# A change to a kernel

A Trainium2 kernel in raw Bass. Each change is traced through the code before it is run; then its result is given, and at the end why.

## The inputs

From the reference program:

~~~python
D_MODEL = 2048
BATCH = 1
SEQ = 512
DEPTH = 1
GRID_W = 64
CTX_LEN = 256
Q_BLOCK = 128
HEAD_DIM = 128
BRANCH_W = 512
N_BRANCHES = 4
MIX_W = N_BRANCHES * BRANCH_W
A_HEADS = 4
A_KV_HEADS = 2
B_HEADS = 4
NA_KH = 8
NA_KW = 16
C_HEADS = 4
C_KV_HEADS = 2
WINDOW = 128
D_HEADS = 4
MLA_KV_RANK = 512
MLA_NOPE = 128
MLA_ROPE = 64
MLA_V = 128
MLA_QK = MLA_NOPE + MLA_ROPE
ROPE_THETA = 10000.0
EPS = 1e-6
IN_SPLITS = (
    A_HEADS * HEAD_DIM, A_KV_HEADS * HEAD_DIM, A_KV_HEADS * HEAD_DIM, BRANCH_W,
    B_HEADS * HEAD_DIM, B_HEADS * HEAD_DIM, B_HEADS * HEAD_DIM, BRANCH_W,
    C_HEADS * HEAD_DIM, C_KV_HEADS * HEAD_DIM, C_KV_HEADS * HEAD_DIM, BRANCH_W,
    D_HEADS * MLA_QK, MLA_KV_RANK, MLA_ROPE, BRANCH_W,
)
IN_COLS = sum(IN_SPLITS)
DEPTH_2 = 2
POOL_WINDOWS = (2, 4, 8, 16)
POOL_GROUPS = len(POOL_WINDOWS)
POOL_WIDTH = D_MODEL // 2
POOL_GC = POOL_WIDTH // POOL_GROUPS
DSA_HEADS = 16
DSA_HEAD_DIM = 64
DSA_WIDTH = DSA_HEADS * DSA_HEAD_DIM
def setup_inputs(seed=0):
    out = dict(first_inputs(seed))
    for name, value in second_inputs(seed + 1).items():
        if name != "x":
            out[name + "_2"] = value
    return out
def setup_inputs(seed=0):
    import zlib
    import numpy as np
    out = dict(_drawn_inputs(seed))
    spreads = {}
    factors = {'ctx': 4.438,
     'norm_g': 8.0,
     'b_ada': 8.0,
     'a_q_g': 8.0,
     'a_k_g': 8.0,
     'b_q_g': 8.0,
     'b_k_g': 8.0,
     'b_rpb': 8.0,
     'c_q_g': 8.0,
     'c_k_g': 8.0,
     'c_sink': 8.0,
     'd_q_g': 8.0,
     'd_k_g': 8.0,
     'd_kv_g': 8.0,
     'd_w_uk': 7.342,
     'even_norm_2': 4.371,
     'even_pool_scale_2': 8.0,
     'even_q_gain_2': 8.0,
     'even_k_gain_2': 8.0,
     'odd_norm_2': 8.0,
     'odd_q_gain_2': 8.0,
     'odd_k_gain_2': 8.0,
     'odd_sinks_2': 50.979}
    for name, (base, spread) in spreads.items():
        noise = np.random.default_rng([zlib.crc32(name.encode()), seed]).standard_normal(out[name].shape)
        drawn = base * np.exp(spread * noise) if base else spread * noise
        out[name] = jnp.asarray(drawn.astype(out[name].dtype))
    for name, factor in factors.items():
        out[name] = (out[name] * factor).astype(out[name].dtype)
    return out
~~~

## The kernel

This version passes the check below. Parts that the changes do not touch are left out, as marked.

~~~python
from contextlib import ExitStack
import numpy as np
import concourse.bass as bass
from concourse import mybir
F32 = mybir.dt.float32
F32R = mybir.dt.float32r
ALU = mybir.AluOpType
ACT = mybir.ActivationFunctionType
AX = mybir.AxisListType.X
P = 128
D = 2048
KT = D // P
HALF = KT // 2
SEQ, CTX = 512, 256
TOK = SEQ + CTX
QT = SEQ // P
EPS = 1e-6
NEG = -1e30
GRID_W = 64
# ... lines 20 to 30 left out
RPB_H, RPB_W = 15, 31
RPB_FLAT = 4 * RPB_H * RPB_W + 2 * GRID_W
# ... lines 33 to 45 left out
def shape_constants():
# ... lines 47 to 50 left out
    half = np.arange(P) // 64
# ... lines 52 to 56 left out
    row, col = (tok // GRID_W).astype(np.float32), (tok % GRID_W).astype(np.float32)
# ... lines 58 to 84 left out
    cs = np.clip(qc - 8, 0, GRID_W - 16)
# ... lines 86 to 91 left out
class Group:
    def __init__(self, kind, n=SEQ, gain=None, rotate=False, ones="ones", per=HEAD, dst=None, j=0, width=P,
                 layer=0):
        self.kind, self.n, self.gain, self.rotate, self.ones, self.per = kind, n, gain, rotate, ones, per
        self.dst, self.j, self.width, self.layer = dst, j, width, layer
        self.gate_cols, self.gate_after, self.fill, self.weights = (), 0, None, None
# ... lines 98 to 104 stand in the diff
    return [(0, min(n, 512))] + ([(512, n)] if n > 512 else [])
def keys(mixer, qt):
    return TOK if mixer != "c" else CTX + P * (3 if 0 < qt < QT - 1 else 2)
# ... lines 108 to 118 left out
def plan():
    count = dict(g=0, r=0, c=0, norm=0, stage=0, aux=0, rope=0, silu=0, copy=0, fp32=0)
    landed = [0, 0]
    raw_free, acc_free = [], []
    order = []
    def group(kind, w, col, **kw):
        G = Group(kind, **kw)
        G.js = G.j % 2
        G.split = kind not in ("kn", "vn")
        G.src = (w, col) if w else None
# ... lines 129 to 139 left out
        G.c, G.cs = count["c"], count["c"] % 2
        count["c"] += 1
        G.acc_free = acc_free[G.c - 2] if G.c >= 2 else None
        if kind in ("norm", "qn", "kn", "ckv"):
# ... lines 144 to 146 left out
        if kind in ("norm", "qn", "kn", "ckv", "plain"):
# ... lines 148 to 163 left out
        if kind in ("copy", "qr", "kr", "vn", "kn"):
            G.copy = count["copy"]
            count["copy"] += 1
# ... lines 167 to 177 stand in the diff
        G = Group(kind, gain=gain, dst=dst, j=j, layer=layer)
        G.js, G.src, G.phase = j % 2, (w, col), 2
        G.t, G.g, G.r, G.c = len(late), count["g"], count["r"], count["c"]
        G.rs, G.cs = G.r % 2, G.c % 2
        for n in "grc":
            count[n] += 1
        G.raw_free, G.acc_free = raw_free[G.r - 2], acc_free[G.c - 2]
        G.dmas = 3 if kind == "ikw" else 1
        landed[G.rs] += 16 * G.dmas
        G.landed = landed[G.rs]
        raw_free.append(("lo_done", 2 * G.g + 2))
        acc_free.append(("taken", G.t + 1))
        if kind in ("norm", "kvn"):
# ... lines 191 to 194 left out
        if kind in ("norm", "kvn", "silu", "plain", "ikw"):
# ... lines 196 to 198 left out
        G.hooks, G.rounds = hooks, rounds
# ... lines 200 to 204 left out
        groups[0].fill = kw.pop("fill", None)
        order.append(("run", dict(groups=groups, **kw)))
    def stage(name, **kw):
        order.append((name, dict(kw, total=dict(count))))
    def mixer(m, c0, heads_kv, rotate):
        q, k = f"{m}_q", f"{m}_k"
        keys = [group("norm", "w_in", c0 + 512 + P * j, n=TOK, gain=k, rotate=rotate, dst="K", j=j)
# ... lines 212 to 215 left out
        if m == "c":
            gs = keys + values()
            gs += queries()
            gs += [group("silu", "w_in", c0 + 512 + 2 * P * heads_kv + P * j, j=j, dst="GATE")
                   for j in range(4)]
            for s in range(8):
                gs[4 + s].gate_cols = (8 + 2 * s, 9 + 2 * s)
# ... lines 223 to 228 stand in the diff
        if m == "a":
            for s in range(4):
                gs[2 + s].gate_cols = (2 * s, 2 * s + 1)
                gs[2 + s].gate_after = 0
# ... lines 233 to 245 stand in the diff
    gs = [group("qr", "w_in", (q0 + 384 * p + 128, q0 + 384 * p + 320), j=p) for p in range(2)]
    gs2 = [group("qn", "w_in", q0 + 192 * h, gain="d_qn", j=h, dst="Q", rotate=h % 2 == 1) for h in range(4)]
    gs3 = [group("silu", "w_in", lat + 512 + 64 + P * j, j=j, dst="GATE") for j in range(4)]
    kn, vn, both = [], [], []
    for kind in ("kn", "kn", "vn", "kn", "vn", "kn", "vn", "vn", "vn", "vn"):
# ... lines 251 to 254 left out
        else:
            h = len(vn)
            vn.append(group("vn", None if h else "w_uv", 0, j=h))
            vn[h].weights = vn[0]
        both.append((kn if kind == "kn" else vn)[-1])
# ... lines 260 to 266 stand in the diff
    for j in range(8):
        after("iq", "even_w_in", E_IQ + P * j, j)
# ... lines 269 to 293 left out
    for G in late:
# ... lines 295 to 300 left out
DSA_UNITS = [(j, qt) for j in range(8) for qt in range(QT)]
# ... lines 302 to 312 left out
def build(nc, T, out):
    order, tail = plan()
    K1 = 1024
    base = 16512
    top = [0]
    def at(name, cols, off, dt=F32, rows=P):
        top[0] = max(top[0], off + 4 * cols)
        assert off + 4 * cols <= nc.sbuf_usable_end - base, name
        return nc.alloc_sbuf_tensor_at(name, [rows, cols], dt, offset=base + off)
# ... lines 322 to 339 left out
    SWAP_A, SWAP_D = const("swap_a_sb", P), const("swap_d_sb", P)
# ... lines 341 to 343 left out
    FOLD = const("fold_sb", 2)
# ... lines 345 to 351 left out
    Q, K = at("q_t", 4 * SEQ, 136 * K1), at("k_t", 4 * TOK, 144 * K1)
    V, VA = at("v_nat", 6 * 512, 156 * K1), at("v_nat_ac", 6 * 256, 150 * K1)
    GADA = [at(f"gate_ring{s}", KT * P, (156 + 8 * s) * K1) for s in range(2)]
    QR = at("q_rope", 2 * SEQ, 168 * K1)
    GATE = at("gate_t", 4 * SEQ, 172 * K1)
    PB = [at(f"p{s}", TOK, (180 + 3 * s) * K1) for s in range(2)]
    PTS = [at(f"p_t{s}", TOK, (186 + 3 * s) * K1) for s in range(2)]
    ON = [at(f"o_nat{s}", P, 192 * K1 + 512 * s) for s in range(2)]
    GROW = at("gate_rows", D, 180 * K1)
# ... lines 361 to 367 stand in the diff
    QRSQ = at("q_rope_sq", 2 * SEQ, 156 * K1)
    KR, KRSQ = at("k_rope", 2 * TOK, 0), at("k_rope_sq", TOK, 160 * K1)
# ... lines 370 to 388 left out
    PS = [at(f"pool_sum{s}", SEQ, (182 + 2 * s) * K1) for s in range(2)]
# ... lines 390 to 410 left out
    rpb_d = nc.dram_tensor("nbr_bias_dram", [GRID_W, RPB_FLAT], F32, kind="Internal").ap()
    with ExitStack() as ctx:
        ACC = ctx.enter_context(nc.psum_tensor("acc", [P, 2, 1024], F32))
        SSQ = ctx.enter_context(nc.psum_tensor("ssq", [P, 1024], F32))
        AUX = ctx.enter_context(nc.psum_tensor("aux", [P, 1024], F32))
        S = {n: ctx.enter_context(nc.semaphore(n)) for n in (
            "loaded", "loaded2", "nbr_spread", "dist_spread", "rb_in", "rb_mm", "rb_tab", "rb_stored", "x_saved", "xi0", "xi1", "xi2", "xi3", "xi4", "xi5", "xl0", "xl1", "xl2", "xl3", "o_spilled",
            "o_loaded", "raw0", "raw1", "ada0", "ada1", "ada2", "ada3", "ga0", "ga1", "nb0", "nb1", "tb0", "tb1",
            "tb2", "tb3", "out0", "out1", "rope_in", "pw_in", "tri_in",
            "x_squared", "x_root", "x_scaled", "x_turned", "x_out_dve", "x_out_act", "x_here", "x_total", "x_std", "cond_clear", "cond_ready",
            "ada_mm", "ada_row", "ada_turned", "ada_cols", "gate_mm", "gate_row", "gate_turned", "gate_taken",
# ... lines 422 to 433 left out
        def need(eng, name, value):
            if isinstance(value, int) and value <= 0:
                return
            eng.wait_ge(S[name], value)
        def release(eng, rule):
            if rule:
                need(eng, rule[0], rule[1])
# ... lines 441 to 459 left out
        for n, (name, G) in enumerate(flat):
# ... lines 461 to 465 left out
        for (n, G), (m, H) in zip(stream, stream[1:]):
# ... lines 467 to 469 left out
        for n, (name, item) in enumerate(order):
# ... lines 471 to 476 left out
        def walk(step, flush, stages):
            prev = prev2 = None
            for name, item in order:
# ... lines 480 to 486 left out
                gs = item["groups"]
# ... lines 488 to 495 left out
        def acc(G, n=None):
# ... lines 497 to 511 left out
        four = lambda b, t: tiles(X6, KT, TOK)[:, 4 * b:4 * b + 4, t * P:(t + 1) * P]
        bank = lambda b, n=512: ACC[:, b // 2, 512 * (b % 2):512 * (b % 2) + n]
# ... lines 514 to 519 stand in the diff
                   "copied": "copy", "stage_used": "stage", "staged": "stage"}
            for n in names:
                need(eng, n, total[key[n]] if n in key else total["g"] * 2)
        block = ctx.enter_context(nc.Block())
        @block.sync
        def _(sp):
            def start(item):
# ... lines 527 to 558 left out
                sp.dma_start(rpb_d, bass.AP(T["rpb"].tensor, 0, [[0, GRID_W], [1, RPB_FLAT]]))\
                  .then_inc(S["nbr_spread"], 16)
# ... lines 561 to 630 left out
        def _(act):
            A = nc.scalar
            def start(item):
# ... lines 634 to 652 left out
                def ada_row(chunk):
# ... lines 654 to 656 left out
                    A.activation(ktile(AROW, b, 512), AUX[:, 512 * b:512 * b + 512], ACT.Copy).then_inc(S["ada_row"], 1)
# ... lines 658 to 683 left out
            def cond(n):
                need(act, "cond_clear", n)
# ... lines 686 to 691 stand in the diff
                elif G.chore == "silu_a":
                    act.wait_ge(S["bias_taken"], 1)
                    act.wait_ge(S["raw_out"], 4)
                    for j in range(4):
                        g = ktile(GATE, j, SEQ)
                        A.activation(g, g, ACT.Silu, bias=BIAS[:, j:j + 1]).then_inc(S["gate_silu"], 1)
                elif G.chore == "load_b":
# ... lines 699 to 704 stand in the diff
                    for j in range(4):
                        g = ktile(GATE, j, SEQ)
                        A.activation(g, g, ACT.Silu, bias=BIAS[:, 4 + j:5 + j]).then_inc(S["gate_silu"], 1)
# ... lines 708 to 712 left out
            def post(G):
# ... lines 714 to 719 left out
                if k == "kn":
                    A.activation(SQ[:, 0:G.n], acc(G), ACT.Square).then_inc(S["staged"], 1)
                    A.activation(out_of(G), acc(G), ACT.Copy).then_inc(S["copied"], 1)
# ... lines 723 to 729 left out
                elif k == "silu":
                    if G.j == 0:
                        need(act, "o_spilled", 16 * (G.silu // 4 + 2))
                    A.activation(out_of(G), acc(G), ACT.Silu).then_inc(S["silu_done"], 1)
                elif k == "qr":
                    A.activation(ktile(QR, G.j, SEQ), acc(G), ACT.Copy)
                    A.activation(ktile(QRSQ, G.j, SEQ), acc(G), ACT.Square).then_inc(S["copied"], 1)
                elif k == "kr":
                    A.activation(KRR[:], acc(G), ACT.Copy)
                    A.activation(KRSQ[:], acc(G), ACT.Square).then_inc(S["copied"], 1)
                elif k == "vn":
                    A.activation(ktile(VD, G.j, 512), acc(G, 512), ACT.Copy).then_inc(S["copied"], 1)
# ... lines 742 to 752 left out
            def step(G, prev, prev2):
# ... lines 754 to 756 left out
                if prev is not None and prev.gate_cols and prev.gate_cols[1] % 4 == 3:
                    c = prev.gate_cols[1] // 4
                    act.wait_ge(S["gate_mm"], 4 * c + 4)
# ... lines 760 to 762 left out
                    A.activation(GROW[:, 512 * r:512 * r + 512], AUX[:, 512:1024], ACT.Copy).then_inc(S["gate_row"], 1)
# ... lines 764 to 770 left out
            def flush(prev, prev2):
                post(prev)
                if prev is not None and prev.gate_cols:
                    act.wait_ge(S["gate_mm"], 8 + KT)
                    A.activation(GROW[:, 3 * 512:], AUX[:, 512:1024], ACT.Copy).then_inc(S["gate_row"], 1)
                std(prev)
# ... lines 777 to 788 stand in the diff
                def exp(n):
                    u = U0 + n
                    nk = keys(m, n % 4)
# ... lines 792 to 798 stand in the diff
                        h = n // 4
                        need(act, "on_ready", u - 7)
# ... lines 801 to 804 left out
                if m == "a":
                    act.wait_ge(S["rb_stored"], 16)
                    act.dma_start(dsa_d, bass.AP(dt_d.tensor, 0, [[w, DSA_HEADS], [0, P], [1, NDIST]]))\
                       .then_inc(S["dist_spread"], 16)
# ... lines 809 to 819 stand in the diff
                    act.dma_start(tiles(OT, 12, SEQ), ot_d.rearrange("k p t -> p k t")).then_inc(S["o_loaded"], 16)
                    for half in range(2):
                        hi(tail[0], half)
                exp(0)
                for n in range(16):
                    u = U0 + n
                    nk = keys(m, n % 4)
                    act.wait_ge(S["t_ready"], u + 1)
                    need(act, "o_ready", u - 1)
                    A.activation(PTS[u % 2][:, 0:nk], SSQ[:, 0:nk], ACT.Copy).then_inc(S["pt_ready"], 1)
                    if n < 15:
                        exp(n + 1)
                    if m == "b" and n in (4, 8):
                        act.wait_ge(S["neg_ready"], U0 + n)
# ... lines 834 to 843 left out
                act.wait_ge(S["out_done"], U0 + 16)
# ... lines 845 to 849 left out
            def index(s):
                j, qt = IDX_UNITS[s]
                nk = P * (qt + 1)
# ... lines 853 to 857 left out
            def dsa(s):
                if 3 <= s < 35:
                    u = s - 3
                    nk = P * (DSA_UNITS[u][1] + 1)
# ... lines 862 to 868 left out
                if s < 32:
                    j, qt = DSA_UNITS[s]
                    nk = P * (qt + 1)
# ... lines 872 to 968 left out
        def _(pool):
            G_ = nc.gpsimd
            def start(item):
                G_.memset(CS[:], 0.0)
                G_.memset(EPS_T[:], EPS).then_inc(S["pool_link"], 1)
                blocks = item["blocks"]
                def full_sum(c):
                    pool.wait_ge(S["half_done"], 2 * blocks[4 + c].g + 2)
                    for k in range(4 * c, 4 * c + 4):
                        G_.tensor_tensor(lat(X6, k), lat(H1L, k).bitcast(F32), lat(H1H, k).bitcast(F32),
                                         ALU.add).then_inc(S["h_sum"], 1)
# ... lines 980 to 992 left out
            def side(G):
                if G is None:
                    return
                if G.kind == "norm" and G.rotate:
                    need(pool, "xn_done", G.norm + 1)
                    if G.n > SEQ:
                        G_.tensor_copy(out_of(G)[:, SEQ:G.n], XN1[:, SEQ:G.n])
                    G_.tensor_tensor(out_of(G)[:, 0:SEQ], XN1[:, 0:SEQ], cos, ALU.mult).then_inc(S["cos_done"], 1)
            def step(G, prev, prev2):
                if G.split:
# ... lines 1003 to 1006 left out
                    if G.next is not None:
                        lo(G.next, 0)
                side(prev)
# ... lines 1010 to 1025 stand in the diff
                    for k in range(12):
                        pool.wait_ge(S["o_hi"], k + 1)
                        G_.tensor_tensor(ktile(OTL, k, SEQ), ktile(OT, k, SEQ), h3(0, k).bitcast(F32),
                                         ALU.subtract).then_inc(S["o_lo"], 1)
                    return
                pool.wait_ge(S["out_done"], U0 + 16)
            def dsa(s):
                if 1 <= s <= 32:
                    u = s - 1
                    qt = DSA_UNITS[u][1]
                    nk, c = P * (qt + 1), 2 * (u % 8)
# ... lines 1037 to 1040 left out
            def swa(s):
                if 1 <= s <= 32:
# ... lines 1043 to 1045 left out
                    if tp == 0:
# ... lines 1047 to 1050 left out
                        both = p[:, :, 1, 0:256]
# ... lines 1052 to 1080 left out
        def _(dve):
# ... lines 1082 to 1177 left out
            def side(G):
                if G is None:
                    return
                if G.kind == "plain":
                    need(dve, "stage_used", G.stage + 1)
                    nt = G.n // P
                    dst = VA if G.width == 256 else V
                    Vv.tensor_copy(tiles(dst, nt, G.width)[:, :, G.j * P:(G.j + 1) * P], tiles(AUX, nt))\
                      .then_inc(S["aux_free"], 1)
            def norm(G):
# ... lines 1188 to 1196 left out
                if k == "norm" and G.rotate:
                    need(dve, "rope_done", G.rope)
                    Vv.scalar_tensor_tensor(out=XN[:, 0:G.n], in0=acc(G), scalar=gain(G), in1=RS, op0=ALU.mult,
                                            op1=ALU.mult).then_inc(S["xn_done"], 1)
                elif k == "norm":
                    Vv.scalar_tensor_tensor(out=out_of(G), in0=acc(G), scalar=gain(G), in1=RS, op0=ALU.mult,
                                            op1=ALU.mult).then_inc(S["xn_done"], 1)
                elif k in ("qn", "kn"):
# ... lines 1205 to 1207 left out
                    if k == "qn":
                        src = dst = ktile(QR, G.j // 2, SEQ)[rows]
                        g = COLS[rows, COL["d_qr"]:COL["d_qr"] + 1]
                    else:
                        src, dst = KRR[rows, :], ktile(KR, G.j // 2, TOK)[rows]
                        g = COLS[rows, COL["d_kr"]:COL["d_kr"] + 1]
                    Vv.scalar_tensor_tensor(out=dst, in0=src, scalar=g, in1=RS[rows, :], op0=ALU.mult,
                                            op1=ALU.mult).then_inc(S["xn_done"], 1)
                else:
# ... lines 1217 to 1220 left out
                    e.then_inc(S["xn_done"], 1)
            def rotate(G):
# ... lines 1223 to 1227 left out
                Vv.tensor_tensor(TMP, AUX[:, 0:SEQ], sin, ALU.mult).then_inc(S["aux_free"], 1)
                need(dve, "aux_free", G.aux + 1)
                if G.kind == "norm":
                    dst = out_of(G)[:, 0:SEQ]
                    need(dve, "cos_done", G.rope + 1)
                else:
                    dst = ktile(QR, G.j // 2, SEQ) if G.kind == "qn" else ktile(KR, G.j // 2, TOK)[:, 0:SEQ]
                    L.link(Vv.tensor_tensor(dst, dst, cos, ALU.mult))
                Vv.tensor_tensor(dst, dst, TMP, ALU.add).then_inc(S["rope_done"], 1)
                need(dve, "rope_done", G.rope + 1)
            def take_bias(r):
                dve.wait_ge(S["bias_turned"], r + 1)
                Vv.tensor_copy(BIAS[:, 4 * r:4 * r + 4].unsqueeze(2),
                               SSQ[:, 1000 + 8 * r:1008 + 8 * r].rearrange("p (j b) -> p j b", b=2)[:, :, 0:1])\
                  .then_inc(S["bias_taken"], 1)
            def step(G, prev, prev2):
                rotate(prev2)
                side(prev)
                norm(prev)
                if prev is not None and prev.fold is not None:
                    take_bias(prev.fold)
# ... lines 1249 to 1269 stand in the diff
                                     AUX[:, 640:640 + n].rearrange("p (g b) -> p g b", b=2),
                                     COLS[:, COL["b_ada"] + 2 * KT:COL["b_ada"] + 3 * KT].unsqueeze(2)
# ... lines 1272 to 1278 stand in the diff
                        Vv.tensor_reduce(NG[:, c:c + 1], s[:, 0:TOK], AX, ALU.max, negate=True)\
                          .then_inc(S["neg_ready"], 1)
                        return
                    need(dve, "t_ready", u - 1)
                    if m == "b":
                        dve.wait_ge(S["bias_ready"], h + 1)
                        a = (6 - 2 * qt) * GRID_W
                        L.link(masked_max(s[:, 0:SEQ], TB[h % 2][:, a:a + SEQ], pb[:, 0:SEQ], NEG, c, c))
                        lat, first = SEQ, NEG
# ... lines 1288 to 1295 left out
                def finish(n):
# ... lines 1297 to 1300 left out
                    Vv.tensor_tensor(o, AUX[:, 512:512 + P], g, ALU.mult).then_inc(S["out_done"], 1)
                def own_lo(h):
                    dve.wait_ge(S["od_hi"], h + 1)
                    Vv.tensor_tensor(ktile(OTL, 12 + h, SEQ), ktile(OT, 12 + h, SEQ), h3(0, 12 + h).bitcast(F32),
                                     ALU.subtract).then_inc(S["od_lo"], 1)
                maxima(0)
                for n in range(16):
                    u = U0 + n
# ... lines 1309 to 1314 stand in the diff
                        own_lo(n // 4 - 1)
                    dve.wait_ge(S["p_ready"], u + 1)
                    if m == "c":
                        L.link(Vv.tensor_tensor(SM[:, c:c + 1], SM[:, c:c + 1], ES[:, c:c + 1], ALU.add))
# ... lines 1319 to 1327 left out
                dve.wait_ge(S["out_done"], U0 + 16)
            def index(s):
                j, qt = IDX_UNITS[s]
                nk = P * (qt + 1)
# ... lines 1332 to 1374 left out
            def dsa(s):
# ... lines 1376 to 1386 left out
                if s < 32:
                    j, qt = DSA_UNITS[s]
                    nk = P * (qt + 1)
                    need(dve, "d_turned", 2 * (s - 4) + 2)
                    for half in range(2):
                        c, slot = 2 * (s % 8) + half, (2 * j + half) % 4
# ... lines 1393 to 1397 left out
                if 3 <= s < 35:
                    u = s - 3
                    nk = P * (DSA_UNITS[u][1] + 1)
# ... lines 1401 to 1590 left out
        def _(pe):
            M = nc.tensor
            def mm(out_, lhsT, rhs, start, stop):
                return M.matmul(out_, lhsT, rhs, start=start, stop=stop, skip_group_check=True)
# ... lines 1595 to 1602 left out
            def start(item):
# ... lines 1604 to 1622 left out
                def fold(chunk):
# ... lines 1624 to 1659 left out
            def first(G):
                if G is None:
                    return
                SQ, k = SQ1, G.kind
                if k in ("norm", "qn", "kn", "ckv"):
                    need(pe, "staged", G.stage + 1)
                    if k != "ckv" or G.j == 0:
                        need(pe, "std_done", G.norm)
                    if k == "kn":
                        need(pe, "copied", G.rope_keys.copy + 1)
                    for a, b in spans(G.n):
                        more = k in ("qn", "kn")
                        e = mm(SSQ[:, a:b], ONES[:], SQ[:, a:b], k != "ckv" or G.j == 0,
                               (G.j == 3) if k == "ckv" else not more)
                        if more:
                            rows = slice(64 * (G.j % 2), 64 * (G.j % 2) + 64)
                            sq = ktile(QRSQ, G.j // 2, SEQ) if k == "qn" else KRSQ
                            e = mm(SSQ[:, a:b], ONES[rows, :], sq[rows, a:b], False, True)
                    e.then_inc(S["stage_used"], 1)
                elif k == "plain":
                    need(pe, "staged", G.stage + 1)
# ... lines 1681 to 1686 stand in the diff
            def second(G):
                if G is None:
                    return
                if G.rotate:
                    need(pe, "xn_done", G.norm + 1)
                    need(pe, "aux_free", G.aux)
                    src, swap = {"norm": lambda: (XN1[:, 0:SEQ], SWAP_A),
                                 "qn": lambda: (ktile(QR, G.j // 2, SEQ), SWAP_D),
                                 "kn": lambda: (ktile(KR, G.j // 2, TOK)[:, 0:SEQ], SWAP_D)}[G.kind]()
                    mm(AUX[:, 0:SEQ], swap[:], src, True, True).then_inc(S["perm_done"], 1)
            def step(G, prev, prev2):
# ... lines 1698 to 1715 left out
                else:
                    hh, hl, n = H1H, H1L, TOK
                    for half in range(2):
                        need(pe, "lo_done", 2 * G.g + half + 1)
                        for k8 in range(HALF):
# ... lines 1721 to 1723 left out
                            w = (ktile(WH[half], k8, P), ktile(WL[half], k8, P))
                            for m, (wt, ht) in enumerate(((w[0], hh), (w[0], hl), (w[1], hh))):
# ... lines 1726 to 1731 stand in the diff
                second(prev)
                for g in G.gate_cols:
# ... lines 1734 to 1736 left out
                    elif g % 4 == 0:
                        pe.wait_ge(S["gate_row"], g // 4)
                    if g == 8:
                        pe.wait_ge(S["cond_ready"], 2)
# ... lines 1741 to 1746 stand in the diff
                        e = mm(SSQ[:, 1000 + 8 * G.fold + 2 * j:1002 + 8 * G.fold + 2 * j],
# ... lines 1748 to 1766 stand in the diff
                    u, h, qt = U0 + n, n // 4, n % 4
                    kv = h // 2 if m in "ac" else h
# ... lines 1769 to 1771 left out
                    parts, at_ = [], 0
                    for a, b in ((lo_key, hi_key), (SEQ, TOK)):
                        while a < b:
                            w = min(b - a, 512 - at_ % 512)
# ... lines 1776 to 1782 stand in the diff
                            e = mm(dst, ktile(QR, h // 2, SEQ)[rows, qt * P:(qt + 1) * P],
                                   ktile(KR, h // 2, TOK)[rows, key:key + w], False, True)
                    e.then_inc(S["s_ready"], 1)
                def out_turn(n):
                    u = U0 + n
# ... lines 1788 to 1794 stand in the diff
                    nb = keys(m, qt) // P
                    pe.wait_ge(S["p_ready"], u + 1)
                    need(pe, "pt_ready", u)
                    for b in range(nb):
# ... lines 1799 to 1801 left out
                        scores(n + 2)
                    if n:
# ... lines 1804 to 1809 stand in the diff
                        tile = lat0 + b if b < nb - 2 else QT + b - (nb - 2)
# ... lines 1811 to 1819 stand in the diff
                if s == 0:
# ... lines 1821 to 1824 left out
                for half in range(2):
                    rows = slice(64 * half, 64 * half + 64)
                    mm((AUX, SSQ)[s % 2][:, 512 * half:512 * half + nk], IQ[rows, j * SEQ + qt * P:j * SEQ + (qt + 1) * P],
                       IK[rows, 0:nk], True, True).then_inc(S["i_scored"], 1)
            def dsa(s):
# ... lines 1830 to 1840 left out
                if s < 32:
                    j, qt = DSA_UNITS[s]
                    nk = P * (qt + 1)
# ... lines 1844 to 1855 left out
                if 3 <= s < 35:
                    u = s - 3
                    qt = DSA_UNITS[u][1]
                    nk = P * (qt + 1)
# ... lines 1860 to 1868 left out
            def swa(s):
                if s >= 3:
# ... lines 1871 to 1877 left out
                    for tl in range(2):
                        t, at_ = 2 * tp + tl, (u % 2) * 512 + tl * P
# ... lines 1880 to 1911 left out
            def late(item):
                unit = dict(index=index, dsa=dsa, swa=swa)
                def first(G):
                    k = G.kind
                    if k in ("norm", "kvn"):
                        pe.wait_ge(S["sq_made"], G.norm + 1)
                        need(pe, "std_made", G.norm)
                        mm(SSQ[:, 0:SEQ], ONES64[:], scratch(G)[0][:], True, True).then_inc(S["sq_summed"], 1)
                    if k == "kvn":
                        pe.wait_ge(S["py_done"], 8)
                        for t in range(QT):
                            e = turn(AUX[:, t * 64:(t + 1) * 64], Y[G.y][64:128, t * P:(t + 1) * P], slice(64, 128))
                        e.then_inc(S["y_turned"], 1)
                    if k == "ikw":
                        pe.wait_ge(S["taken"], G.t + 1)
                        for t in range(QT):
                            e = turn(AUX[:, t * 16:(t + 1) * 16], Y[G.y][64:80, t * P:(t + 1) * P], slice(64, 80))
                        e.then_inc(S["y_turned"], 1)
                    if k == "plain":
                        pe.wait_ge(S["taken"], G.t + 1)
                        need(pe, "y_copied", 2 + G.j)
                        for t in range(QT):
                            e = turn(AUX[:, t * P:(t + 1) * P], Y[G.y][:, t * P:(t + 1) * P])
                        e.then_inc(S["y_turned"], 1)
                    if k == "wout" and G.j == KT - 1:
                        pe.wait_ge(S["sum_done"], KT * (G.layer + 1))
                        mm(SSQ[:, 0:SEQ], ONES[:], SUMN[:], True, True).then_inc(S["x_total"], 1)
                    if k == "final":
                        final_turn(G)
# ... lines 1941 to 1946 left out
                def second(G):
                    if G.kind == "pin" and G.j % 2:
                        pe.wait_ge(S["pooled"], G.j + 1)
                        pe.wait_ge(S["i_relu"], 24)
                        need(pe, "py_done", G.j - 1)
                        pe.wait_ge(S["pw_in"], 16)
                        for b in range(2):
                            for ct in range(2):
                                at_ = (G.j - 1 + ct) * 256 + b * P
                                e = mm(AUX[:, b * 512:(b + 1) * 512], PW[:, at_:at_ + P], PL[(G.j - 1 + ct) % 4][:],
                                       ct == 0, ct == 1)
                        e.then_inc(S["pool_mm"], 1)
# ... lines 1959 to 1978 left out
                for G in item["groups"]:
                    release(pe, G.acc_free)
                    at_first = 5 if prev is not None and prev.kind == "wout" else 3
                    for k in range(KT):
                        half, k8 = k // HALF, k % HALF
# ... lines 1984 to 1987 left out
                        for m, (wt, ht) in enumerate(((WH, hh), (WH, hl), (WL, hh))):
# ... lines 1989 to 1994 stand in the diff
                            x_turn(G)
                        if k == KT - 1 and prev is not None:
                            second(prev)
# ... lines 1998 to 2038 left out
~~~

## The check

Each version is built for the chip and then run in the instruction-level simulator with its race detector on. The run must end, and the outputs must be finite and agree with the reference within bounds. A version can fail by a data race, a semaphore race, a deadlock, NaN or inf, wrong values, a read of memory that it has not written, or a refusal by the build. The simulator fills memory that was never written with NaN and refuses most reads of bytes that still belong to an earlier tile.

## Change 1, to the kernel above

~~~diff
--- before.py
+++ after.py
@@ -98,7 +98,7 @@
         self.src, self.dmas, self.raw_free, self.landed, self.rs, self.cs, self.split = None, 0, None, 0, 0, 0, True
         self.g = self.r = self.c = self.norm = self.stage = self.aux = self.rope = self.silu = 0
         self.copy = self.resid = self.fp32 = 0
-        self.fold, self.chore, self.first_use = None, None, False
+        self.fold, self.chore, self.first_use, self.after_turns = None, None, False, 0
         self.phase, self.next, self.primed, self.whole = 1, None, False, False
         self.t = self.y = self.hooks = self.rounds = self.gate_before = 0
 def spans(n):
@@ -167,11 +167,13 @@
         if kind in ("kn", "vn"):
             G.fp32 = count["fp32"]
             count["fp32"] += 1
+        G.emptied = None
         acc_free.append({"norm": ("xn_done", G.norm + 1),
                          "qn": ("xn_done", G.norm + 1),
                          "ckv": ("staged", G.stage + 1),
                          "plain": ("staged", G.stage + 1),
                          "silu": ("silu_done", G.silu + 1)}.get(kind, ("copied", G.copy + 1)))
+        G.emptied = acc_free[G.c]
         return G
     late = []
     def after(kind, w, col, j, layer=0, dst=None, gain=None, hooks=(), rounds=0):
@@ -223,6 +225,7 @@
                 gs[4 + s].gate_after = gs[3].aux + 1
             gs[0].chore = gs[1].chore = "cond"
             gs[0].chore = "clear"
+            gs[2].after_turns = 32
             return gs
         gs = keys + queries()
         gs += values()
@@ -233,13 +236,14 @@
             gs[5].fold, gs[7].fold = 0, 1
             gs[7].chore, gs[6].first_use = "silu_a", True
         else:
-            gs[1].chore, gs[9].chore = "load_b", "silu_b"
+            gs[1].chore, gs[3].chore, gs[7].chore, gs[9].chore = "load_b", "bias_in", "bias_add", "silu_b"
+            gs[8].after_turns = 16
         return gs
     blocks = [group("block", "w_in", c, j=b) for c in (A0 + 1024, B0 + 1536) for b in range(4)]
     stage("start", blocks=blocks)
     for m, c0, kv, rotate in (("a", A0, 2, True), ("b", B0, 4, False), ("c", C0, 2, True)):
         run(mixer(m, c0, kv, rotate), fill=0 if m == "a" else None)
-        stage("attend", mixer=m)
+        stage("attend", mixer=m, last=order[-1][1]["groups"][-2:])
     q0, lat = D0, D0 + 768
     gs4 = [group("kr", "w_in", lat + 512, n=TOK, j=0)]
     gs5 = [group("ckv", "w_in", lat + P * j, n=TOK, j=j) for j in range(4)]
@@ -260,7 +264,7 @@
     raw_free[kn[0].r] = ("fp32_done", kn[-1].fp32 + 1)
     raw_free[vn[0].r] = ("fp32_done", vn[-1].fp32 + 1)
     run(gs4 + gs5 + gs + gs2 + gs3 + both)
-    stage("attend", mixer="d")
+    stage("attend", mixer="d", last=both[-2:], keys=kn)
     at4 = lambda name, first: tuple((4 * q + 4, name, first + q) for q in range(4))
     for j in range(KT):
         after("wout", "w_out", P * j, j)
@@ -361,7 +365,7 @@
     CKV = at("ckv_t", 4 * TOK, 180 * K1)
     SQ1, RS1 = at("staged1", TOK, 193 * K1), at("rstd1", TOK, 196 * K1)
     XN1, TMP1 = at("normed1", TOK, 199 * K1), at("rotated1", SEQ, 202 * K1)
-    TB = [at(f"nbr_bias{s}", 14 * GRID_W, 193 * K1 + 3584 * s) for s in range(2)]
+    TB = [at(f"nbr_bias{s}", 14 * GRID_W, (168 + 31 * s) * K1) for s in range(2)]
     MASKS = at("masks_sb", 3 * P + CTX + GRID_W, 204 * K1)
     WIN, ZERO, COLM = MASKS[:, 0:384], MASKS[:, 384:640], MASKS[:, 640:704]
     KRR = at("k_rope_raw", TOK, 204 * K1)
@@ -514,6 +518,7 @@
         CHUNK = [SCALE + 4 * c for c in range(4)] + [SHIFT + 4 * c for c in range(4)]
         lat = lambda t, k: t[:, k * TOK:k * TOK + SEQ]
         ctxt = lambda t, k: t[:, k * TOK + SEQ:(k + 1) * TOK]
+        slot = lambda item, u: (u + 1 + item["last"][1].cs) % 2
         FIRST_U = {"a": 0, "b": 16, "c": 32, "d": 48}
         def settled(eng, total, names):
             key = {"xn_done": "norm", "rope_done": "rope", "silu_done": "silu", "aux_free": "aux",
@@ -686,6 +691,12 @@
                 A.activation(CS[:].rearrange("p (k c) -> p k c", c=32)[:, :, 0:2],
                              COLS[:, COL["cond"]:COL["cond"] + 32].rearrange("p (k b) -> p k b", b=2), ACT.Silu)\
                  .then_inc(S["cond_ready"], 1)
+            def nbr(h):
+                for r in range(2):
+                    act.dma_start(
+                        TB[h % 2][64 * r:64 * r + 64, :].rearrange("p (v c) -> p v c", c=GRID_W),
+                        bass.AP(rpb_d.tensor, GRID_W + h * RPB_H * RPB_W + (1 - r) * RPB_W + 15,
+                                [[RPB_FLAT - 1, GRID_W], [RPB_W, 14], [1, GRID_W]])).then_inc(S[f"nb{h % 2}"], 16)
             def chore(G):
                 if G.chore == "cond":
                     cond(1)
@@ -699,6 +710,11 @@
                     act.wait_ge(S["gb_saved"], 16)
                     act.wait_ge(S["o_spilled"], 16)
                     act.dma_start(tiles(GATE, 4, SEQ), gb_d.rearrange("k p t -> p k t")).then_inc(S["gb_in"], 16)
+                elif G.chore == "bias_in":
+                    act.wait_ge(S["nbr_spread"], 16)
+                    act.wait_ge(S["gate_mm"], 8)
+                    nbr(0)
+                    nbr(1)
                 elif G.chore == "silu_b":
                     act.wait_ge(S["bias_taken"], 2)
                     act.wait_ge(S["gb_in"], 16)
@@ -777,12 +793,6 @@
             def attend(item):
                 m = item["mixer"]
                 U0 = FIRST_U[m]
-                def nbr(h):
-                    for r in range(2):
-                        act.dma_start(
-                            TB[h % 2][64 * r:64 * r + 64, :].rearrange("p (v c) -> p v c", c=GRID_W),
-                            bass.AP(rpb_d.tensor, GRID_W + h * RPB_H * RPB_W + (1 - r) * RPB_W + 15,
-                                    [[RPB_FLAT - 1, GRID_W], [RPB_W, 14], [1, GRID_W]])).then_inc(S[f"nb{h % 2}"], 16)
                 def own_hi(h):
                     act.wait_ge(S["out_done"], U0 + 4 * h + 4)
                     A.activation(h3(0, 12 + h), ktile(OT, 12 + h, SEQ), ACT.Copy).then_inc(S["od_hi"], 1)
@@ -792,7 +802,7 @@
                     act.wait_ge(S["neg_ready"], u + 1)
                     c = u % 8
                     need(act, "t_ready", u - 1)
-                    src = ACC[:, u % 2, 0:nk] if m in "ad" else PB[u % 2][:, 0:nk]
+                    src = ACC[:, slot(item, u), 0:nk] if m in "ad" else PB[u % 2][:, 0:nk]
                     e = A.activation(PB[u % 2][:, 0:nk], src, ACT.Exp, bias=NG[:, c:c + 1],
                                      accum_out=SM[:, c:c + 1])
                     if m == "c":
@@ -809,11 +819,6 @@
                 if m == "c":
                     act.dma_start(swa_d, bass.AP(dt_d.tensor, NDIST, [[w, BIAS_HEADS], [0, P], [1, NDIST_W]]))\
                        .then_inc(S["dist_spread"], 16)
-                if m == "b":
-                    act.wait_ge(S["nbr_spread"], 16)
-                    settled(act, item["total"], ("xn_done", "rope_done", "stage_used", "aux_free"))
-                    nbr(0)
-                    nbr(1)
                 if m == "d":
                     settled(act, item["total"], ("xn_done", "half_done"))
                     act.wait_ge(S["o_spilled"], 48)
@@ -1010,16 +1015,21 @@
                 if G.chore == "clear":
                     pool.wait_ge(S["out_done"], FIRST_U["b"] + 16)
                     G_.memset(CS[:], 0.0).then_inc(S["cond_clear"], 1)
+                if G.chore == "bias_add":
+                    for h in (0, 1):
+                        add_columns(h)
+            def add_columns(h):
+                tb = TB[h % 2][:].rearrange("p (v c) -> p v c", c=GRID_W)
+                pool.wait_ge(S[f"nb{h % 2}"], 32 * (h // 2 + 1))
+                G_.tensor_tensor(tb, tb, COLM.unsqueeze(1).to_broadcast([P, 14, GRID_W]), ALU.add)\
+                  .then_inc(S["bias_ready"], 1)
             step.eng = pool
             def attend(item):
                 m = item["mixer"]
                 U0 = FIRST_U[m]
                 if m == "b":
-                    for h in range(4):
-                        tb = TB[h % 2][:].rearrange("p (v c) -> p v c", c=GRID_W)
-                        pool.wait_ge(S[f"nb{h % 2}"], 32 * (h // 2 + 1))
-                        G_.tensor_tensor(tb, tb, COLM.unsqueeze(1).to_broadcast([P, 14, GRID_W]), ALU.add)\
-                          .then_inc(S["bias_ready"], 1)
+                    for h in (2, 3):
+                        add_columns(h)
                 if m == "d":
                     for half in range(2):
                         lo(tail[0], half)
@@ -1249,21 +1259,20 @@
             step.eng = dve
             def flush(prev, prev2):
                 rotate(prev2)
-                side(prev)
                 norm(prev)
                 rotate(prev)
-                if prev is not None and prev.fold is not None:
-                    take_bias(prev.fold)
             def masked_max(psum, bias, pb, first, c, c2):
                 return Vv.tensor_tensor_reduce(out=pb, in0=psum, in1=bias, scale=1.0, scalar=first, op0=ALU.add,
                                                op1=ALU.max, accum_out=MX[:, c2:c2 + 1])
             def attend(item):
                 m = item["mixer"]
                 U0 = FIRST_U[m]
-                settled(dve, item["total"], ("silu_done",))
-                if m in "ab":
-                    dve.wait_ge(S["gate_silu"], 4 if m == "a" else 8)
-                if m == "c":
+                def gates():
+                    settled(dve, item["total"], ("silu_done",))
+                    if m in "ab":
+                        dve.wait_ge(S["gate_silu"], 4 if m == "a" else 8)
+                    if m != "c":
+                        return
                     dve.wait_ge(S["gate_turned"], 1)
                     n = 2 * KT
                     Vv.tensor_tensor(ADA[:, 4 * KT:6 * KT].rearrange("p (g b) -> p g b", b=2),
@@ -1272,7 +1281,7 @@
                                      .to_broadcast([P, KT, 2]), ALU.add).then_inc(S["gate_taken"], 1)
                 def maxima(n):
                     u, h, qt = U0 + n, n // 4, n % 4
-                    c, s = u % 8, ACC[:, u % 2, :]
+                    c, s = u % 8, ACC[:, slot(item, u), :]
                     pb = PB[u % 2]
                     dve.wait_ge(S["s_ready"], u + 1)
                     if m in "ad":
@@ -1309,6 +1318,11 @@
                     c = u % 8
                     if n < 15:
                         maxima(n + 1)
+                    if n == 0:
+                        side(item["last"][1])
+                        if item["last"][1].fold is not None:
+                            take_bias(item["last"][1].fold)
+                        gates()
                     if n:
                         finish(n - 1)
                     if m == "d" and n > 4 and n % 4 == 2:
@@ -1681,6 +1695,7 @@
                     need(pe, "aux_free", G.aux)
                     if G.first_use:
                         pe.wait_ge(S["gate_row"], 2)
+                    need(pe, "out_done", G.after_turns)
                     for t in range(G.n // P):
                         e = turn(AUX[:, t * P:(t + 1) * P], SQ[:, t * P:(t + 1) * P])
                     e.then_inc(S["stage_used"], 1)
@@ -1726,6 +1741,8 @@
                                 for a, b in spans(G.n):
                                     e = mm(acc(G)[:, a:b], wt, ht[:, k * n + a:k * n + b],
                                            k == 0 and m == 0, k == KT - 1 and m == 2)
+                            if half == 0 and k8 == 1:
+                                finish_turns()
                             if half == 0 and k8 == 2:
                                 first(prev)
                         e.then_inc(S["half_done"], 1)
@@ -1741,6 +1758,9 @@
                         need(pe, "aux_free", G.gate_after)
                     pe.wait_ge(S[f"ga{g % 2}"], 16 * (g // 2 + 1))
                     ada_piece(AUX[:, 512:1024], GADA[g % 2], g % 4).then_inc(S["gate_mm"], 1)
+                if G.kind != "plain":
+                    fold_bias(G)
+            def fold_bias(G):
                 if G.fold is not None:
                     pe.wait_ge(S["gate_row"], G.fold + 1)
                     for j in range(4):
@@ -1748,19 +1768,25 @@
                                GROW[:, 512 * G.fold + j * P:512 * G.fold + (j + 1) * P], FOLD[:], True, True)
                     e.then_inc(S["bias_turned"], 1)
             step.eng = pe
+            held = []
             def flush(prev, prev2):
-                first(prev)
-                second(prev)
+                if prev.kind != "plain":
+                    first(prev)
+                    second(prev)
+            def finish_turns():
+                while held:
+                    held.pop()(15)
             def attend(item):
                 m = item["mixer"]
                 U0 = FIRST_U[m]
-                settled(pe, item["total"], ("xn_done", "rope_done", "silu_done", "aux_free", "copied"))
-                if m == "c":
+                last = item["last"]
+                settled(pe, item["total"], ("xn_done", "rope_done"))
+                def gate_columns():
                     pe.wait_ge(S["gate_row"], 6)
+                    settled(pe, item["total"], ("aux_free",))
                     for g in range(KT):
                         e = mm(AUX[:, 640 + 2 * g:642 + 2 * g], GROW[:, g * P:(g + 1) * P], FOLD[:], True, True)
                     e.then_inc(S["gate_turned"], 1)
-                    pe.wait_ge(S["gate_taken"], 1)
                 vv, width = (VA, 256) if m in "ac" else (V if m == "b" else VD, 512)
                 kk = KD if m == "d" else K
                 def scores(n):
@@ -1776,7 +1802,7 @@
                             parts.append((at_, a, w))
                             at_, a = at_ + w, a + w
                     for c, key, w in parts:
-                        dst = ACC[:, u % 2, c:c + w]
+                        dst = ACC[:, slot(item, u), c:c + w]
                         e = mm(dst, q, kk[:, kv * TOK + key:kv * TOK + key + w], True, m != "d")
                         if m == "d":
                             rows = slice(64 * (h % 2), 64 * (h % 2) + 64)
@@ -1788,7 +1814,14 @@
                     pe.wait_ge(S["on_ready"], u + 1)
                     need(pe, "out_done", u)
                     turn(AUX[:, 512:512 + P], ON[u % 2][:]).then_inc(S["turned"], 1)
+                release(pe, last[0].emptied)
                 scores(0)
+                if last[1].kind == "plain":
+                    first(last[1])
+                    fold_bias(last[1])
+                if m == "c":
+                    gate_columns()
+                release(pe, last[1].emptied)
                 scores(1)
                 for n in range(16):
                     u, h, qt = U0 + n, n // 4, n % 4
@@ -1804,6 +1837,8 @@
                         out_turn(n - 1)
                     pe.wait_ge(S["pt_ready"], u + 1)
                     need(pe, "on_ready", u)
+                    if n == 0:
+                        settled(pe, item["total"], ("aux_free", "copied"))
                     kv = h // 2 if m in "ac" else h
                     lat0 = 0 if m != "c" else max(0, qt - 1)
                     for b in range(nb):
@@ -1811,9 +1846,7 @@
                         e = mm(AUX[:, 0:P], PTS[u % 2][:, b * P:(b + 1) * P],
                                vv[:, tile * width + kv * P:tile * width + (kv + 1) * P], b == 0, b == nb - 1)
                     e.then_inc(S["o_ready"], 1)
-                out_turn(15)
-                if m != "d":
-                    pe.wait_ge(S["out_done"], U0 + 16)
+                held.append(out_turn)
             def index(s):
                 j, qt = IDX_UNITS[s]
                 nk = P * (qt + 1)
@@ -1989,6 +2022,8 @@
                             e = mm(acc(G), ktile(wt[half], k8, P), ht, k == 0 and m == 0, k == KT - 1 and m == 2)
                         if k8 == HALF - 1:
                             e.then_inc(S["half_done"], 1)
+                        if k == 1:
+                            finish_turns()
                         if k == at_first and prev is not None:
                             first(prev)
                         if k == 11 and G.kind == "wout" and G.layer == 0:
~~~

### Trace

1. Diff inventory, in order.
- `Group`/`plan`: `after_turns`, `emptied`; `after_turns` is 32 on c's gs[2] and 16 on b's gs[8]. New b chores `bias_in` (gs[3]) and `bias_add` (gs[7]). `last`/`keys` go into the attend items.
- `TB` moves to 168 K and 199 K.
- `slot(item, u)` replaces `u % 2` for ACC, in ACT, DVE and PE.
- ACT: `nbr(0)`, `nbr(1)` move into a chore, and one `settled` is removed.
- Pool: `add_columns(0)` and `(1)` move into gs[7] of b.
- DVE: `side`, `take_bias`, `silu_done`/`gate_silu` and the gate add leave `flush` and the head of attend; they now run at n == 0, after `maxima(1)`.
- PE: `first` of the last plain group, and its `fold_bias`, run between `scores(0)` and `scores(1)`. `gate_columns` also moves there. `out_turn(15)` is held until the next group's k8 == 1. The waits `silu_done`, `gate_taken` and `out_done` are removed, and `aux_free`/`copied` are moved.

2. TB space. Each is 14*64*4 = 3584 bytes. TB0 covers 168 K to 171.5 K, which is inside `q_rope` (168 to 172 K) and the upper half of `gate_ring1` (164 to 172 K). TB1 covers 199 K to 202.5 K, over `normed1` and 512 bytes of `rotated1`. Could the DMA in b overwrite a live gate ring? `act.wait_ge(S["gate_mm"], 8)` covers the reads of columns 0 to 7. The ring's loads for 8 and 9 are on sync lines left out; they share bytes with `v_nat`, which b itself uses. XN1 and TMP1 were used by a's rotations, which precede `out_done` 16, and ACT waited for `U0 + 16`. b does not rotate. QR is next written by ACT in d. Nothing printed shows a fault.

3. TB values. `nb0` and `nb1` get 2*16 = 32 each, and `add_columns` waits for 32*(h//2+1) = 32, then 64 for h = 2, 3. `bias_ready` still counts 1 to 4 in the same order. The increments and their targets match.

4. ACC slots. With `last[1].cs` = 1 and u = 0, the slot is (0+1+1)%2 = 0, the bank pair of `last[0]`; unit 1 takes slot 1. `release(pe, last[0].emptied)` precedes `scores(0)`, and `last[1].emptied` precedes `scores(1)`. With cs = 0 the pairs swap consistently in all three engines. Slot reuse is closed by those releases.

5. Can `held` deadlock? Pool and ACT wait for `out_done` U0+16 at the end of attend, and PE makes that possible only inside the next group, after `need(pe, "lo_done", 2 * G.g + half + 1)`. Pool's step has `if G.next is not None: lo(G.next, 0)`, so half 0 of a successor is split one step earlier; before the tail, both halves are split in attend d. Whether `next` crosses the attend lies in left-out lines. No cycle is shown. `out_turn(15)` waits `on_ready`, so DVE has finished with AUX[:, 0:128] before the next group's `second` writes there.

6. c's gate columns. PE writes AUX[:, 640:672] (second AUX bank) after `gate_row` 6 and the `aux_free` settle. DVE reads them in `gates()` at n == 0. PE's next write to that bank is `out_turn(0)` at n = 1, behind `on_ready` U0+1, which follows `gates()` on DVE. The first output product goes to AUX[:, 0:128], the other bank. This ordering holds through `on_ready`.

7. Mixer a's last group. gs = 2 keys + 4 queries + 2 values, so gs[7] is plain with `fold = 1`. PE order: `scores(0)`, `first(gs[7])` into AUX, `fold_bias` into SSQ[:, 1008:1016] (`bias_turned` = 2), `scores(1)`, then unit 0. SSQ is [P, 1024] fp32, so columns 512 to 1023 form its second bank, and 1008 lies there.
The transposes of unit 0 fill SSQ[:, 0:768]: `keys("a", 0)` = TOK = 768, and ACT reads `SSQ[:, 0:nk]`. So key blocks 4 and 5 (columns 512 to 767) are written by PE in that same second bank.

8. Question: is DVE's `take_bias(1)`, which reads `SSQ[:, 1000 + 8 * r:1008 + 8 * r]`, ordered before those transposes?
The PE side at n = 0 has `pe.wait_ge(S["p_ready"], u + 1)` = 1 and `need(pe, "pt_ready", 0)`, which returns at once. `p_ready` 1 comes from ACT's `exp(0)`, whose DVE condition is `neg_ready` 1, raised by `maxima(0)`.
DVE order now: `maxima(0)`, `maxima(1)`, `side(gs[7])`, `take_bias(1)`. So `p_ready` 1 implies only that `maxima(0)` is complete, and the bias read comes two instructions or more later.
The other chain is `bias_turned`: PE to DVE only. The return signal `bias_taken` 2 is waited for by ACT's `silu_b` in the next run, not by PE.

9. Did the old order close it? In the old `flush`, `take_bias(1)` preceded DVE's attend, so `neg_ready` 1, and through it `p_ready` 1, came after the bias read. That transitive order was lost when the read moved after `maxima(1)`. Does a printed line replace it? `settled(pe, ..., ("aux_free", "copied"))` at n == 0 stands after `pe.wait_ge(S["pt_ready"], u + 1)`, so after the transposes; `aux_free` is also raised by `side`, before the bias read. Between `for b in range(nb):` and `scores(n+2)` three lines are left out, loop body and loop end; their text is not printed.

10. Is it only formal? The columns are disjoint (512 to 767 against 1008 to 1015), so no value is shared, but the Trainium skill's PSUM page states that two engines on one bank and quadrant at once collide, even at disjoint columns. In time, ACT's exponential of 768 columns runs while DVE does `maxima(1)` over 768 and then a copy of 768 out of PSUM, so PE reaches its transposes about when DVE reaches the bias read. Nothing printed holds either back.

11. Remaining places. In b, gs[11] has no fold, so `side` reads AUX only, and PE's AUX writes wait for `aux_free` or `on_ready`. In d, the KD copies precede `last[0].emptied` on ACT's count, and the V copies are settled by `copied` before the first output product. `after_turns` = 16 and 32 equal the `out_done` totals of a and of a+b, and PE has issued `out_turn(15)` by then. These close.

12. Weighing: the only unclosed access is `take_bias(1)` in attend a against PE's transposes in the second SSQ bank, met early in the run, before any value could go wrong. The hidden priming of the next group is a smaller risk of deadlock. The forecast is a PSUM bank conflict reported as a data race.

Verdict before the run: it fails with a data race (chance of passing: 30 in 100).

### Result

The version failed with a data race.

~~~text
RaceCondition: Single-core race (core 0)
WRITE(p0_94) without proper synchronization with prior op READ(gate_rows_100) which is PE instruction #1283, but this WRITE is only synchronized with PE instructions through #1276.
Prior Instruction I-10249 :  PE Matmult wait:S[gate_row]>=2 out=[dt.float32@ssq_set+1008:[[1024, 128], [1, 2]]] in=[dt.float32@fold_sb_74_set:[[2, 128], [1, 2]], dt.float32@gate_rows_100_set+512:[[2048, 128], [1, 128]]] start_tensor_calc=True stop_tensor_calc=True tile_size=(128, 128) tile_position=(0, 0) 
Current Instruction I-1103 : ACT Activation wait:S[neg_ready]>=1 out=[dt.float32@p0_94_set:[[768, 128], [1, 768]], dt.float32@row_sum_80_set:[[8, 128], [1, 1]]] in=[dt.float32@acc_set:[[2048, 128], [1, 768]], dt.float32@neg_max_79_set:[[8, 128], [1, 1]], 1, 0] func=ActivationFunctionType.Exp  update:S[p_ready]++1
~~~

## Trying a fix

ACT's `exp(0)` writes `p0` while PE #1283, a `fold_bias` matmul, may still read `gate_rows`. `GROW` starts at 180 K and spans 8 K; its columns 512 to 1023 lie at 182 K to 184 K, while `p0` covers 180 K to 183 K. The change put `fold_bias(last[1])` after `scores(0)`, so `neg_ready` 1 orders ACT only through #1276. ACT needs `bias_turned` 2 before `exp(0)` in a. The same slip is in c: `gate_columns()` reads all of `GROW` after `scores(0)`, while DVE's `maxima(0)` writes `PB[0]`, since `exp` reads `PB` there; DVE needs `gate_turned` first. The trace's step 8 hazard also stands, so PE's first transposes in a need `bias_taken` 2. Waits at the consumers keep the moved work in place.

~~~diff
--- before.py
+++ after.py
@@ -826,4 +826,6 @@
                     for half in range(2):
                         hi(tail[0], half)
+                if m == "a":
+                    act.wait_ge(S["bias_turned"], 2)
                 exp(0)
                 for n in range(16):
@@ -1313,4 +1315,6 @@
                     Vv.tensor_tensor(ktile(OTL, 12 + h, SEQ), ktile(OT, 12 + h, SEQ), h3(0, 12 + h).bitcast(F32),
                                      ALU.subtract).then_inc(S["od_lo"], 1)
+                if m == "c":
+                    dve.wait_ge(S["gate_turned"], 1)
                 maxima(0)
                 for n in range(16):
@@ -1827,4 +1831,6 @@
                     u, h, qt = U0 + n, n // 4, n % 4
                     nb = keys(m, qt) // P
+                    if m == "a" and n == 0:
+                        pe.wait_ge(S["bias_taken"], 2)
                     pe.wait_ge(S["p_ready"], u + 1)
                     need(pe, "pt_ready", u)
~~~

`bias_turned` 2 follows the last fold matmul, so `exp(0)` and everything later on ACT comes after the reads of `GROW`. `gate_turned` does the same for DVE in c. No cycle appears: the fold precedes `scores(1)`, and `take_bias(1)` needs only both score products. The counts match. The remaining risk is a second overlap or a left-out wait affected by the held `out_turn(15)` or the moved `TB`, which the first error hid. Chance of passing: 72 in 100.

The patched version passed the check.

The pass confirms `bias_turned` 2 as a cure for the reported pair; the patched version was not run on a chip. `exp(0)` in a loses its overlap with the fold, `maxima(0)` in c its overlap with `gate_columns`. No run tested the c or `bias_taken` hunk alone, and the DVE write of `PB[0]` that the c hunk guards stands in left-out lines; the printed `exp(0)` also writes `PB[0]` in c, and its wait for `neg_ready` did not cover `gate_columns` before the patch. "Needs only both score products" is false: `side` first waits `need(dve, "stage_used", G.stage + 1)`, and `take_bias(1)` waits for `bias_turned` 2.

## Why change 1 failed

The rule comes from the code and the message: a write must be ordered after earlier reads of the same bytes, whatever names the buffers carry. Before the change the fold ran in `step`, ahead of `scores(0)`, so `s_ready` covered it. A chip is exposed too: the Trainium skill's big-picture page calls unsynchronised access by independent engines a real hazard, and PE could read exponentials as bias.

The trace in hindsight. The forecast was right, but by a wrong cause. Steps 7 and 8 found the moved `fold_bias`, but followed its SSQ output and never its GROW input. Step 12, "the only unclosed access is `take_bias(1)`", is false: the reported pair is also unordered, and its write comes before the transposes blamed.

Step 6 checked only AUX and missed that `gate_columns` reads GROW in c. The SSQ conflict of steps 8 to 10 was not shown by any run and rests partly on left-out lines; the patched version closes it with `bias_taken` 2. Step 5's deadlock doubt, also resting on left-out lines, is settled for the simulator: the patched version keeps the held turns and passes.

To carry over. When an instruction is moved past the one whose semaphore releases other engines, list the bytes of its inputs as well as its output, by address, and check what those engines then access in every overlaid buffer: their writes against its inputs, their reads and writes against its output; in PSUM, check their every access to the same bank and quadrant, even at disjoint columns.
